# A change to a kernel

A Trainium2 kernel in Tile. Each change is traced through the code before it is run; then its result is given, and at the end why.

## The inputs

From the reference program:

~~~python
D_MODEL = 2048
BATCH = 1
SEQ = 256
DEPTH = 2
N_MIXERS = 2
N_CONV_LAYERS = (DEPTH + 1) // 2
N_DN_LAYERS = DEPTH // 2
CONV_KERNEL = 31
DN_HEAD_K = 128
DN_HEAD_V = 128
DN_NUM_K_HEADS = D_MODEL // DN_HEAD_K
DN_NUM_V_HEADS = 2 * DN_NUM_K_HEADS
DN_KEY_DIM = DN_NUM_K_HEADS * DN_HEAD_K
DN_VALUE_DIM = DN_NUM_V_HEADS * DN_HEAD_V
DN_QKV_DIM = 2 * DN_KEY_DIM + DN_VALUE_DIM
DN_IN_DIM = DN_QKV_DIM + DN_VALUE_DIM + 4 * DN_NUM_V_HEADS
DN_SHORT_CONV = 5
CHUNK = 64
FFN_HIDDEN = ((8 * D_MODEL // 3 + 255) // 256) * 256
RMS_EPS = 1e-6
LN_EPS = 1e-5
kernel_name = "hybrid_conformer_gdn_encoder"
~~~

The reference program's inputs, by name, type and shape:

~~~text
x: float32 [1, 256, 2048]
mix_norm: float32 [2, 2048]
ffn_norm: float32 [2, 2048]
final_norm: float32 [2048]
cv_w_pw1: float32 [1, 2048, 4096]
cv_b_pw1: float32 [1, 4096]
cv_w_dw: float32 [1, 31, 2048]
cv_b_dw: float32 [1, 2048]
cv_ln_g: float32 [1, 2048]
cv_ln_b: float32 [1, 2048]
cv_w_pw2: float32 [1, 2048, 2048]
cv_b_pw2: float32 [1, 2048]
dn_w_in: float32 [1, 2048, 12416]
dn_w_conv: float32 [1, 5, 8192]
dn_a_log: float32 [1, 2, 32]
dn_dt_bias: float32 [1, 2, 32]
dn_norm_w: float32 [1, 128]
dn_w_out: float32 [1, 4096, 2048]
ffn_w_gate_up: float32 [2, 2048, 11264]
ffn_w_down: float32 [2, 5632, 2048]
~~~

## The kernel

This version passes the check below. Parts that the changes do not touch are left out, as marked.

~~~python
from contextlib import ExitStack, nullcontext
import concourse.bass as bass
import concourse.tile as tile
from concourse import mybir
from concourse._compat import with_exitstack
F32 = mybir.dt.float32
F32R = mybir.dt.float32r
AF = mybir.ActivationFunctionType
ALU = mybir.AluOpType
AX = mybir.AxisListType
P = 128
S = 256
D = 2048
KD = D // P
FFN = 5632
KF = FFN // P
NKH = 16
NVH = 32
TAPS = 31
CK = 8
CS = 4
NEG = -1.0e30
PSB = {"lin": 3, "sum": 1, "a": 1, "b": 2, "g": 1}
HP = 550
OUT0 = 26
LAST = 2500
ORDER = "q0 zzz q1 zzzzzzzz q2 v0 q3 zzz v1 q4 v2 q5 zzz v3 q6 v4 q7 zzz v5 v6 zzzz v7 zzzzzzzz".split()
LAG = 6
STEP = 3
CHAIN = 1200
FIRST = 4
SHIFTED = 6
NPE = [5] * 12 + [6, 6, 6, 13]
NPOOL = [11] * 12 + [11, 11, 11, 4]
NDIAG = 16
WP = 800
RAW = 3
HI = 4
XB = 6
FIRSTS = 4
PRE = 4
MORE = 2
PAR = {}
_n = 0
for _name, _w in (
    ("mixn", 2 * KD), ("ffnn", 2 * KD), ("finn", KD), ("bpw1", 2 * KD),
    ("bdw", KD), ("lng", KD), ("lnb", KD), ("bpw2", KD), ("wcv", 64 * 5), ("nw", 1),
    ("alog", 1), ("dtb", 1), ("wdw", KD * TAPS),
):
    PAR[_name] = _n
    _n += _w
NPAR = _n
CST = {}
NRES = PAR["wdw"]
_n = 0
for _name, _w in (
    ("ident", P), ("ones", P), ("le", P), ("ge", P), ("lt", P), ("gt", P), ("maskf", P), ("maskb", P),
    ("sel", 16), ("bmask", 4), ("fm", 1), ("bm", 1), ("sgn", 1), ("mhalf", 1),
    ("eps6", 1), ("eps5", 1),
# ... lines 60 to 62 left out
NCST = _n
def fv(ap, off, *dims):
    return bass.AP(ap.tensor, ap.offset + off, [list(ap.ap[0]), *[list(d) for d in dims]])
class Trunk:
    def __init__(self, ctx, tc, x, par, cst, pw1, pw2, win, wout, gu, dn, out):
# ... lines 68 to 70 left out
        nc = self.nc
        pool = lambda name, **kw: ctx.enter_context(tc.tile_pool(name=name, bufs=1, **kw))
        self.cp = pool("const")
        self.wp = pool("weights")
        self.sp = pool("small")
        self.xp = pool("acts")
        self.ps = pool("psum", space=bass.MemoryType.PSUM)
        self.uid = 0
        self.pending = None
        self.tasks = None
        self.ahead = self.more = None
        self.split_ahead = []
        self.turn = False
        self.parts, self.nsplit = None, 0
        self.cst = self.cp.tile([P, NCST], F32, name="cst_sb")
        self.par = self.cp.tile([P, NRES], F32, name="par_sb")
        self.dram = pool("scratch", space=bass.MemoryType.DRAM)
        self.h_d = self.dram.tile([P, KD, S], F32, name="h_d")
    def new_h(self):
        self.hs = ExitStack()
        hp = self.hs.enter_context(self.tc.tile_pool(name=self.nm("resid"), bufs=1))
        self.h = [hp.tile([P, S], F32, tag=f"h{k}", name=self.nm(f"h{k}")) for k in range(KD)]
    def load_h(self, src, a=0, b=KD):
        for k in range(a, b):
            self.nc.sync.dma_start(self.h[k], src[:, k, :])
    def load_first(self, srcs):
        nc = self.nc
        raws = [self.raw_tile() for _ in range(2 * len(srcs))]
        part = lambda c, a, b: [
            nc.sync.dma_start(raws[c // CK * len(srcs) + i][:, (a + c % CK) * P : (b + c % CK) * P],
                              s[:, (c + a) * P : (c + b) * P]) for i, s in enumerate(srcs)]
        self.load_h(self.x, 0, 1)
        nc.scalar.dma_start(self.par, self.par_d[:, :NRES])
        part(0, 0, CS)
        self.load_h(self.x, 1, CS)
        part(CS, 0, CS)
        self.load_h(self.x, CS, CK)
        part(CK, 0, CK)
        self.load_h(self.x, CK, KD)
        nc.sync.dma_start(self.cst, self.cst_d)
        self.ahead = [raws[: len(srcs)], raws[len(srcs) :]]
    def free_h(self):
        self.hs.close()
    def nm(self, base):
        self.uid += 1
        return f"{base}_{self.uid}"
    def c(self, name, i=0, n=None):
        w = n if n is not None else 1
        return self.cst[:, CST[name] + i : CST[name] + i + w]
    def mat(self, name):
        return self.cst[:, CST[name] : CST[name] + P]
    def p(self, name, i=0):
        return self.par[:, PAR[name] + i : PAR[name] + i + 1]
    def raw_tile(self):
        self.turn = not self.turn
        pool = self.more if self.more is not None and self.turn else self.wp
        return pool.tile([P, CK * P], F32, tag="raw", bufs=RAW, name=self.nm("raw"))
    def raw_weights(self, src, k0, n):
        raw = self.raw_tile()
        self.raw_dma = self.nc.sync.dma_start(raw[:, : n * P], src[:, k0 * P : (k0 + n) * P])
        return raw
    def halves(self, raw, i, n, pool=None):
        nc = self.nc
        r = raw[:, i * P : (i + n) * P]
        self.nsplit += 1
        bufs = XB if pool else HI
        if self.parts is not None and self.nsplit % 3 == 0:
            pool, bufs = self.parts, MORE
        hi, lo = ((pool or self.wp).tile([P, CS * P], F32R, tag=t, bufs=bufs, name=self.nm(t))[:, : n * P] for t in ("hi", "lo"))
        with self.tc.high_priority(WP):
            nc.scalar.copy(hi, r)
            nc.vector.tensor_tensor(lo, r, hi.bitcast(F32), op=ALU.subtract)
        return [(hi[:, x * P : (x + 1) * P], lo[:, x * P : (x + 1) * P]) for x in range(n)]
    def products(self, srcs, kt, acts, wide=False, tags=("lin",), pool=None, order=None):
        nc = self.nc
        order = order or range(kt)
        accs = [self.ps.tile([P, 512], F32, tag=t, bufs=PSB[t], name=self.nm("acc")) for t in tags]
        for k0 in range(0, kt, CK):
            n = min(CK, kt - k0)
            raws = self.ahead.pop(0) if self.ahead else [self.raw_weights(s, k0, n) for s in srcs]
            for i in range(0, n, CS):
                m = min(CS, n - i)
                ws = [self.split_ahead.pop(0) if self.split_ahead else self.halves(r, i, m, pool) for r in raws]
                for x in range(k0 + i, k0 + i + m):
                    k = order[x]
                    a = acts[k]
                    first, last = x == 0, x == kt - 1
                    for acc, w in zip(accs, ws):
                        hi, lo = w[k - k0 - i]
                        if wide:
                            if not first:
                                nc.tensor.matmul(acc[:, S:], lo, a[:, :S], start=False, stop=False)
                            nc.tensor.matmul(acc, hi, a, start=first, stop=last)
                            if first:
                                nc.tensor.matmul(acc[:, S:], lo, a[:, :S], start=False, stop=False)
                        else:
                            nc.tensor.matmul(acc[:, :S], hi, a[:, :S], start=first, stop=False)
                            nc.tensor.matmul(acc[:, :S], hi, a[:, S:], start=False, stop=False)
                            nc.tensor.matmul(acc[:, :S], lo, a[:, :S], start=False, stop=last)
                if self.tasks is not None:
                    self.step()
        if self.pending is not None:
            with self.tc.high_priority(HP):
                self.rstd = self.pending()
            self.pending = None
        return [(acc[:, :S], acc[:, S:]) if wide else acc[:, :S] for acc in accs]
    def spawn(self, task):
        self.tasks.append([self.now, task])
    def step(self):
        self.now += 1
        for t in list(self.tasks):
            if t[0] <= self.now:
                with self.tc.high_priority(CHAIN):
                    n = next(t[1], None)
                if n is None:
                    self.tasks.remove(t)
                else:
                    t[0] = self.now + n
    def linear(self, src, kt, acts, wide=False):
        return self.products([src], kt, acts, wide)[0]
    def split(self, dst, src, eng=None):
        nc = self.nc
        nc.scalar.copy(dst[:, :S], src)
        (eng or nc.vector).tensor_tensor(dst[:, S:], src, dst[:, :S].bitcast(F32), op=ALU.subtract)
    def norm_begin(self):
        self.ss = self.sp.tile([P, S], F32, tag="ss", bufs=2, name=self.nm("ss"))
        self.ss_n = 0
        self.xs = [None] * KD
    def norm_tile(self, k, wname, wi, prep=True, first=None):
# ... lines 200 to 202 left out
        if prep:
            xs = self.xp.tile([P, 2 * S], F32R, tag=f"xs{k}", name=self.nm(f"xs{k}"))
# ... lines 205 to 212 left out
        if self.ss_n:
            sq = (first or self.sp).tile([P, S], F32, tag="m" if first else "sq", bufs=4 if first else 1, name=self.nm("sq"))
        last = not prep and k == KD - 1
# ... lines 216 to 218 left out
        else:
            (nc.vector if last else nc.gpsimd).tensor_tensor(sq, h, h, op=ALU.mult)
        self.rest = sq if last else None
        if last:
            self.warm(AF.Sqrt, self.ss)
        elif self.ss_n:
            (nc.vector if first else nc.gpsimd).tensor_tensor(self.ss, self.ss, sq, op=ALU.add)
        self.ss_n += 1
    def token_sum(self, *ts):
        acc = self.ps.tile([P, S], F32, tag="sum", bufs=PSB["sum"], name=self.nm("tsum"))
        for n, t in enumerate(ts):
            self.nc.tensor.matmul(acc, self.mat("ones"), t, start=(n == 0), stop=(n == len(ts) - 1))
        return acc
    def warm(self, func, after):
        t = self.sp.tile([P, 1], F32, tag="warm", bufs=1, name=self.nm("warm"))
        self.nc.scalar.activation(t, after[:, :1], func)
    def rsqrt(self, src, scale, eps, then=None, out=None):
        nc = self.nc
        r = self.sp.tile([P, S], F32, tag="rstd", bufs=2, name=self.nm("rstd"))
        nc.scalar.activation(r, src, AF.Sqrt, scale=scale, bias=eps)
        if then is not None:
            self.warm(then, r)
        out = r if out is None else out
        nc.vector.reciprocal(out, r)
        return out
    def norm_end(self):
        ss = [self.ss] if self.rest is None else [self.ss, self.rest]
        self.pending = lambda: self.rsqrt(self.token_sum(*ss), 1.0 / D, self.c("eps6"))
    def conv_module(self, next_norm):
        nc, tc, sp = self.nc, self.tc, self.sp
        self.new_h()
        self.load_first([self.pw1[0], self.pw1[KD]])
        with tc.tile_pool(name="conv", bufs=1, reuse_waits="tile") as cv:
            self.norm_begin()
            with tc.high_priority(HP):
                for k in range(KD):
                    self.norm_tile(k, "mixn", 0, first=cv)
            self.norm_end()
            xs = self.xs
            new = lambda tag, bufs: cv.tile([P, S], F32, tag=tag, bufs=bufs, name=self.nm(tag))
            half = TAPS // 2
            wdw = cv.tile([P, KD * TAPS], F32, name="wdw")
            nc.sync.dma_start(wdw, self.par_d[:, NRES:])
            ups = []
            for i in range(4):
                up = cv.tile([P, S + 2 * half], F32, name=f"up{i}")
                nc.gpsimd.memset(up[:, :half], 0.0)
                nc.gpsimd.memset(up[:, half + S :], 0.0)
                ups.append(up)
            us, ds = [], []
            shift = None
            sums = {}
            def add(key, t, n, last):
                if n == 0:
                    tag = "a" if key == "s1" else "sum"
                    sums[key] = self.ps.tile([P, S], F32, tag=tag, bufs=PSB[tag], name=self.nm(key))
                nc.tensor.matmul(sums[key], self.mat("ones"), t, start=(n == 0), stop=last)
            def second(j):
                d = us[j]
                if j < SHIFTED:
                    nc.gpsimd.tensor_tensor(d, d, shift, op=ALU.subtract)
                if j >= FIRST:
                    add("s1", d, j - FIRST, j == KD - 1)
                sq = new("lsq", 2)
                self.sq_done = nc.scalar.activation(sq, d, AF.Square)
                add("s2", sq, j, j == KD - 1)
                ds.append(d)
            for j in range(KD):
                if j == 0:
                    pa, pg = self.products([self.pw1[j], self.pw1[KD + j]], KD, xs, tags=("lin", "lin"))
                else:
                    pa = self.linear(self.pw1[j], KD, xs)
                rstd = self.rstd
                ta, tg = new("ta", 2), new("tg", 2)
                up = ups[j % 4]
                u = up[:, half : half + S]
# ... lines 295 to 297 left out
                with tc.high_priority(LAST if j == KD - 1 else 0):
                    nc.vector.tensor_tensor(tg, pg, rstd, op=ALU.mult)
                    nc.scalar.activation(tg, tg, AF.Sigmoid, bias=self.p("bpw1", KD + j))
                    nc.vector.scalar_tensor_tensor(u, ta, self.p("bpw1", j), tg, op0=ALU.add, op1=ALU.mult)
                    w = lambda t: wdw[:, j * TAPS + t : j * TAPS + t + 1]
                    x = lambda t: up[:, t : t + S]
                    acc = new(f"a{j}", 1)
                    npe, npool = NPE[j], NPOOL[j]
                    own = None
                    if j == KD - 1:
                        own = self.ps.tile([P, S], F32, tag="b", bufs=PSB["b"], name=self.nm("own"))
                    diags = []
                    for t in range(2, 2 + npe):
                        g = cv.tile([P, P], F32, tag="diag", bufs=NDIAG, name=self.nm("diag"))
                        nc.scalar.activation(g, self.mat("ident"), AF.Copy, scale=w(t))
                        diags.append(g)
                    r = [self.ps.tile([P, S], F32, tag=g, bufs=PSB[g], name=self.nm("r")) for g in ("b", "g")]
                    for n, g in enumerate(diags):
                        nc.tensor.matmul(r[0], g, x(2 + n), start=(n == 0), stop=(n == npe - 1))
                    if j < SHIFTED:
                        nc.scalar.activation(r[1], x(1), AF.Copy, scale=w(1))
                    else:
                        nc.vector.scalar_tensor_tensor(r[1], x(1), w(1), shift, op0=ALU.mult, op1=ALU.subtract)
                    nc.scalar.activation(acc, x(0), AF.Identity, scale=w(0), bias=self.p("bdw", j))
                    for t in range(2 + npe, 2 + npe + npool):
                        m = new("m", 4)
                        scaled = nc.scalar.activation(m, x(t), AF.Copy, scale=w(t))
                        nc.gpsimd.tensor_tensor(acc, acc, m, op=ALU.add)
                    rs = (own, r[1]) if own else r
                    for n, t in enumerate(range(2 + npe + npool, TAPS)):
                        o = rs[n % 2]
                        if n == 0 and own:
                            nc.vector.tensor_scalar(o, x(t), w(t), None, op0=ALU.mult)
                        else:
                            nc.vector.scalar_tensor_tensor(o, x(t), w(t), o, op0=ALU.mult, op1=ALU.add)
                    if own:
                        self.more = cv
                        with tc.issue_after(self.raw_dma.ins):
                            raws = [self.raw_weights(self.pw2[c], 0, CK) for c in range(FIRSTS)]
                        pre = [None] * FIRSTS
                        def highs(c):
                            r = raws[c][:, : CS * P]
                            hi, lo = (cv.tile([P, CS * P], F32R, tag=t, bufs=XB, name=self.nm(t)) for t in ("hi", "lo"))
                            nc.scalar.copy(hi, r)
                            pre[c] = (r, hi, lo)
                        def weights(c, after):
                            r, hi, lo = pre[c]
                            with tc.issue_after(after.ins):
                                nc.vector.tensor_tensor(lo, r, hi.bitcast(F32), op=ALU.subtract)
                            pre[c] = [(hi[:, x * P : (x + 1) * P], lo[:, x * P : (x + 1) * P]) for x in range(CS)]
                        with tc.issue_after(scaled.ins):
                            for c in range(PRE):
                                highs(c)
                    if own:
                        part = new("part", 1)
                        nc.vector.tensor_copy(part, own)
                        for o in (r[1], r[0]):
                            t = nc.vector.tensor_tensor(part, o, part, op=ALU.add)
                        weights(0, t)
                        t = nc.vector.tensor_tensor(acc, acc, part, op=ALU.add)
                        weights(1, t)
                        weights(2, t)
                    else:
                        for o in r:
                            nc.vector.tensor_tensor(acc, acc, o, op=ALU.add)
                us.append(acc)
                if j < FIRST:
                    add("s1", acc, j, j == FIRST - 1)
                if j == KD - 1:
                    self.warm(AF.Sqrt, tg)
                if j == FIRST - 1:
                    shift = new("shift", 1)
                    nc.scalar.activation(shift, sums["s1"], AF.Copy, scale=1.0 / (FIRST * P))
                    for i in range(FIRST):
                        second(i)
                elif j >= FIRST:
                    second(j)
            dm, dq, var = new("dm", 1), new("dq", 1), new("var", 1)
            lr, ml = (self.ps.tile([P, S], F32, tag="b", bufs=PSB["b"], name=self.nm("ln")) for _ in range(2))
            order = range(KD)
            ys = [cv.tile([P, 2 * S], F32R, tag=f"y{j}", name=self.nm("y")) for j in order]
            with tc.high_priority(HP), tc.manual_schedule(engines={mybir.EngineType.DVE, mybir.EngineType.Activation}):
                nc.vector.tensor_scalar(dm, sums["s1"], 1.0 / D, None, op0=ALU.mult)
                nc.scalar.activation(dq, sums["s1"], AF.Square, scale=1.0 / D)
                known = nc.vector.scalar_tensor_tensor(var, sums["s2"], 1.0 / D, dq, op0=ALU.mult, op1=ALU.subtract)
                rt = self.sp.tile([P, S], F32, tag="rstd", bufs=2, name=self.nm("rstd"))
                nc.scalar.activation(rt, var, AF.Sqrt, scale=1.0, bias=self.c("eps5"))
                self.warm(AF.Silu, rt)
                nc.vector.reciprocal(lr, rt)
                nc.vector.tensor_tensor(ml, dm, lr, op=ALU.mult)
                for n in range(KD + 4):
                    if n < KD:
                        nc.vector.tensor_tensor(ds[n], ds[n], lr, op=ALU.mult)
                    if 0 <= n - 1 < KD:
                        d = ds[n - 1]
                        ml_done = nc.vector.tensor_tensor(d, d, ml, op=ALU.subtract)
                        ml_done = ml_done if n < 5 else ml_kept
                        ml_kept = ml_done
                        nc.scalar.activation(d, d, AF.Silu, scale=self.p("lng", n - 1), bias=self.p("lnb", n - 1))
                    if 0 <= n - 2 < KD:
                        nc.scalar.copy(ys[n - 2][:, :S], ds[n - 2])
                    if 0 <= n - 4 < KD:
                        y = ys[n - 4]
                        nc.vector.tensor_tensor(y[:, S:], ds[n - 4], y[:, :S].bitcast(F32), op=ALU.subtract)
            self.norm_begin()
            weights(3, known)
            with tc.issue_after(ml_done.ins):
                self.ahead, self.split_ahead = [raws], pre[:PRE]
                first = self.products(self.pw2[:FIRSTS], KD, ys, wide=True, tags=("lin", "lin", "lin", "g", "a")[:FIRSTS], pool=cv, order=order)
            self.more = None
            self.turn = False
            for j in range(KD):
                a0, a1 = first[j] if j < FIRSTS else self.linear(self.pw2[j], KD, ys, wide=True)
                nc.vector.scalar_tensor_tensor(
                    self.h[j], a0, self.p("bpw2", j), self.h[j], op0=ALU.add, op1=ALU.add)
                nc.vector.tensor_tensor(self.h[j], a1, self.h[j], op=ALU.add)
                self.norm_tile(j, *next_norm)
            self.norm_end()
    def ffn(self, layer, next_norm, prep=True, store=False):
        nc, tc, sp = self.nc, self.tc, self.sp
        xs = self.xs
        with tc.tile_pool(name=f"ffn{layer}", bufs=1, reuse_waits="tile") as fp:
            hid = []
            for j in range(KF):
                self.more = fp if j > 1 else None
                new = lambda tag: fp.tile([P, S], F32, tag=tag, bufs=2, name=self.nm(tag))
                g0, g1 = self.linear(self.gu[layer, j], KD, xs, wide=True)
                rstd = self.rstd
                tg, tu, hf = new("tg"), new("tu"), new("hf")
                nc.scalar.copy(tg, g1)
                nc.vector.tensor_tensor(tg, g0, tg, op=ALU.add)
                nc.vector.tensor_tensor(tg, tg, rstd, op=ALU.mult)
                nc.scalar.activation(tg, tg, AF.Silu)
                nc.gpsimd.tensor_tensor(tg, tg, rstd, op=ALU.mult)
                u0, u1 = self.linear(self.gu[layer, KF + j], KD, xs, wide=True)
                nc.scalar.copy(tu, u1)
                nc.vector.tensor_tensor(tu, u0, tu, op=ALU.add)
                nc.vector.tensor_tensor(hf, tu, tg, op=ALU.mult)
                hs = fp.tile([P, 2 * S], F32R, tag=f"hs{j}", name=self.nm("hs"))
                self.split(hs, hf)
                hid.append(hs)
            self.norm_begin()
            for j in range(KD):
                for acc in self.linear(self.dn[layer, j], KF, hid, wide=True):
                    nc.vector.tensor_tensor(self.h[j], acc, self.h[j], op=ALU.add)
                if store:
                    nc.sync.dma_start(self.h_d[:, j, :], self.h[j])
                self.norm_tile(j, *next_norm, prep=prep)
            self.more = None
            self.norm_end()
    def deltanet(self, next_norm):
# ... lines 449 to 451 left out
        self.c_d = dram.tile([NVH, 2 * S], F32, name="c_d")
        self.a_d = [dram.tile([P, 1024], F32, name=f"a_d{v}") for v in range(NVH)]
        self.z_d = [dram.tile([P, S], F32, name=f"z_d{v}") for v in range(NVH)]
        self.y_d = [dram.tile([P, S], F32, name=f"y_d{v}") for v in range(NVH)]
        G = NKH // 2
        with (tc.tile_pool(name="dn0", bufs=1, reuse_waits="tile") as d0,
              tc.tile_pool(name="dn1", bufs=1, reuse_waits="tile") as d1):
# ... lines 459 to 462 left out
            self.v, self.gated, self.inv, self.rt, self.heads_done = {}, 0, {}, {}, [False] * G
            xd = {}
            for what in ORDER:
                n = int(what[1:]) if what[0] in "qv" else 0
                if what[0] == "q":
                    self.dn_qk(n, xd)
                elif what[0] == "v":
                    for i in range(4 * n, 4 * n + 4):
# ... lines 471 to 481 left out
        with (tc.tile_pool(name="out0", bufs=1, reuse_waits="tile") as o0,
              tc.tile_pool(name="out1", bufs=1, reuse_waits="tile") as o1):
            ys = []
            for v in range(NVH):
                y = o0.tile([P, S], F32, tag="y", bufs=4, name=self.nm("y"))
                nc.sync.dma_start(y, self.y_d[v])
                t = (o0 if v < OUT0 else o1).tile([P, 2 * S], F32R, tag=f"ys{v}", name=self.nm("ys"))
                self.split(t, y)
                ys.append(t)
            self.norm_begin()
            first = self.products(self.wout[:3], NVH, ys, wide=True, tags=("lin", "lin", "lin"))
            for j in range(KD):
                for acc in first[j] if j < 3 else self.linear(self.wout[j], NVH, ys, wide=True):
                    nc.vector.tensor_tensor(self.h[j], acc, self.h[j], op=ALU.add)
                self.norm_tile(j, *next_norm)
            self.norm_end()
    DN = {
        "t": (S, 2), "u": (S, 2), "th": (S, 2), "s2": (S, 3), "qk": (S, 4), "sq": (S, 2), "kk": (4 * P, 1), "kq": (4 * P, 1),
        "cb": (2 * S, 2), "e": (768, 2), "am": (1024, 2), "ar": (1024, 2), "zr": (S, 4), "xd": (16 * P, 2),
        "w0": (1024, 1), "pd": (1024, 1), "F": (256, 1), "pb": (16 * P, 2), "z32": (8 * P, 1), "z64": (8 * P, 1), "bl": (8 * 64, 1),
        "w1s": (S, 2), "w2s": (S, 2), "rx": (S, 2), "ot": (S, 4), "on": (S, 2), "v": (S, 6),
        "stk": (1024, 1), "tri": (1024, 1), "na": (1, 1), "nwh": (1, 1), "dg": (128, 1), "cr": (64, 1),
        "os": (8, 2), "rt": (24, 4), "rs": (S, 1),
    }
    EARLY = {"stk", "tri", "z32", "z64", "bl", "xd", "w0", "pd", "F", "cb", "e", "am", "kk", "kq", "qk", "rs", "sq"}
    def d(self, tag, rows=P):
        n, bufs = self.DN[tag]
        pool = self.d0 if tag in self.EARLY else self.d1
        return pool.tile([rows, n], F32, tag=tag, bufs=bufs, name=self.nm(tag))
    def pst(self, tag, rows=P):
        n, bufs = S if tag in ("b", "sum") else 4 * P, PSB[tag]
        return self.ps.tile([rows, n], F32, tag=tag, bufs=bufs, name=self.nm("ps" + tag))
    def dn_setup(self):
        nc = self.nc
        self.filled = False
        self.S, self.T = self.d("stk"), self.d("tri")
# ... lines 518 to 527 left out
    def dn_gates(self):
        nc = self.nc
        V = nc.vector
        acc = self.linear(self.win[96], KD, self.xs)
        y, e, r, s, m, q = self.d("t"), self.d("u"), self.d("th"), self.d("s2"), self.d("th"), self.d("s2")
        V.tensor_tensor(y, acc, self.rstd, op=ALU.mult)
        V.tensor_scalar(y, y, self.c("sgn"), self.p("dtb"), op0=ALU.mult, op1=ALU.add)
        V.scalar_tensor_tensor(e, y, -1.0, y, op0=ALU.mult, op1=ALU.max)
        nc.scalar.activation(e, e, AF.Exp, scale=-1.0)
        V.tensor_scalar(m, y, 0.0, None, op0=ALU.max)
        V.tensor_scalar(r, e, 2.0, None, op0=ALU.add)
# ... lines 539 to 548 left out
        for b in range(2):
            nc.tensor.transpose(tp[:, b * P : (b + 1) * P], m[:, b * P : (b + 1) * P], self.mat("ident"))
        gt = self.d("v")
        nc.scalar.copy(gt, tp)
        gt = gt.rearrange("p (b r) -> p b r", b=2)
        mats = (self.mat("le"), self.mat("ge"))
        ct = self.pst("b")
        for d in range(2):
# ... lines 557 to 579 left out
        acc = self.linear(self.win[n], KD, self.xs)
        t, u = self.d("t"), self.d("u")
        w = lambda i: self.p("wcv", n * 5 + i)
        nc.vector.tensor_tensor(t, acc, self.rstd, op=ALU.mult)
        nc.scalar.activation(u, t, AF.Copy, scale=w(2))
# ... lines 585 to 590 left out
    def silu2(self, u, tag):
        nc = self.nc
        th, s2 = self.d("th"), self.d(tag)
        nc.scalar.activation(th, u, AF.Tanh, scale=0.5)
        nc.vector.scalar_tensor_tensor(s2, th, 1.0, u, op0=ALU.add, op1=ALU.mult)
        return s2
    def dn_qk(self, g, xd):
        nc = self.nc
        act, sqs = [], []
        self.spawn(self.dn_norm(g, act, sqs, xd))
        for r in range(4):
            s2 = self.short_conv((r % 2) * NKH + 2 * g + r // 2)
            sq = self.d("sq")
            nc.scalar.activation(sq, s2, AF.Square)
            act.append(s2)
            sqs.append((self.now, sq))
    def dn_norm(self, g, act, sqs, xd):
        nc = self.nc
        ss = None
# ... lines 610 to 638 left out
    def dn_front(self, g, qk, xds):
        nc = self.nc
        xd = xds[g] = self.d("xd")
        for h in range(2):
# ... lines 643 to 655 left out
            for w in range(2):
# ... lines 657 to 679 left out
                nc.sync.dma_start(self.a_d[v], a)
    def dn_fill(self, x, xd):
        while self.filled:
            yield 1
        self.filled = x == 1
        for q in range(4):
            pr = slice(32 * q, 32 * q + 32)
            for d in range(2):
                blocks = fv(xd[pr], d * 8 * P + 32 * q, (2 * P, 4), (P, 2), (1, 32))
                self.nc.scalar.activation(fv(self.S[pr], 32 * (16 * x + 2 * d), (128, 4), (32, 2), (1, 32)), blocks, AF.Copy, scale=-1.0)
            yield 1
    def dn_lanes(self, inv):
        nc = self.nc
        V, S, T = nc.vector, self.S, self.T
# ... lines 694 to 696 left out
        def turned(dst, src):
            for a in range(0, 32, 8):
                nc.scalar.activation(nt(dst, a, 8), tr(src, a, 8), AF.Copy, scale=bm)
# ... lines 700 to 705 left out
        at = lambda r, c: c * 32 + r
        R = S
        V.tensor_copy(fv(T, at(0, 1), (66, 16)), fv(L, at(0, 1), (66, 16)))
        F = self.d("F")
# ... lines 710 to 720 left out
        for s in (4, 8, 16):
            for p in range(16 // s):
                b = 2 * s * p
                F = self.d("F")
# ... lines 725 to 750 left out
    def dn_inverse(self, x, xd, tt, tb):
        nc = self.nc
        V, A = nc.vector, nc.scalar
        z32, z64, bl, pb = self.z32, self.z64, self.bl, self.pb[x]
        rows = lambda a, n: slice(32 * a, 32 * (a + n))
        copy = lambda dst, src: A.copy(dst, src)
# ... lines 757 to 770 left out
        def each(lhs, rhs, n, es=range(8)):
            o = self.pst("a")
            for m, e in enumerate(es):
                nc.tensor.matmul(o[:, m * n : (m + 1) * n], lhs[:, e * P : (e + 1) * P], rhs(e), start=True, stop=True)
            return o
# ... lines 776 to 793 left out
        for h in range(2):
            o = each(z64, lambda e: fv(pb, (4 * (e // 2) + e % 2) * P + 64, (2 * P - 64, 2), (1, 64)), P, range(4 * h, 4 * h + 4))
            for d in range(2):
                r = rows(2 * d, 2)
                V.tensor_copy(pbv(r, d, 64 * (1 - d), 64, 2 * h, 2), fv(o[r], 64 * d, (2 * P, 2), (P, 2), (1, 64)))
            yield STEP
    def dn_heads(self, g):
        nc = self.nc
        blk = lambda t, m: t[:, m * P : (m + 1) * P]
        while g not in self.inv or (g and not self.heads_done[g - 1]) or any(4 * g + i not in self.v for i in range(4)):
            yield 1
        pb, rt = self.inv.pop(g), self.rt.pop(g)
        ot, os = [None] * 4, self.d("os")
        def two(terms):
            o = self.pst("b")
            for b, (l, r) in enumerate(terms):
                nc.tensor.matmul(blk(o, b), l, r, start=True, stop=True)
            return o
        def head(i):
            v = self.v.pop(4 * g + i)
            inv = lambda m: blk(pb, 4 * i + m)
            ar = self.d("ar")
            nc.sync.dma_start(ar, self.a_d[4 * g + i])
            w1, w2, rx = self.d("w1s"), self.d("w2s"), self.d("rx")
            nc.scalar.copy(w1, two(((inv(0), blk(v, 0)), (inv(3), blk(v, 1)))))
            yield
            o = two(((blk(ar, 7), blk(w1, 1)), (blk(ar, 6), blk(w1, 0))))
            nc.vector.tensor_tensor(rx, v, o[:, :S], op=ALU.subtract)
            yield
            nc.scalar.copy(w2, two(((inv(2), blk(rx, 0)), (inv(1), blk(rx, 1)))))
            yield
            fa, ba, fb, bb = blk(w1, 0), blk(w2, 0), blk(w2, 1), blk(w1, 1)
            o = self.pst("b")
            for b, terms in ((0, ((1, fa), (3, ba), (5, bb))), (1, ((0, fa), (2, fb), (4, bb)))):
                for n, (l, r) in enumerate(terms):
                    nc.tensor.matmul(blk(o, b), blk(ar, l), r, start=(n == 0), stop=(n == 2))
            t = self.d("ot")
            nc.scalar.copy(t, o[:, :S])
            for b in range(2):
                nc.scalar.activation(blk(o, b), blk(t, b), AF.Square, accum_out=os[:, 2 * i + b : 2 * i + b + 1])
            ot[i] = t
            yield
        for h in range(2):
            for _ in zip(head(2 * h), head(2 * h + 1)):
                yield STEP
        self.heads_done[g] = True
        osv, rq = fv(os, 0, (4, 2), (2, 2), (1, 2)), fv(rt, 8, (2, 2), (0, 2), (4, 2))
        nc.vector.tensor_tensor(osv, osv, rq, op=ALU.mult)
        nc.vector.tensor_tensor(osv, osv, rq, op=ALU.mult)
        nc.vector.tensor_scalar(os, os, P ** -2.0, self.c("eps6"), op0=ALU.mult, op1=ALU.add)
        nc.gpsimd.tensor_tensor(os, os, self.c("mhalf").broadcast_to([P, 8]), op=ALU.pow)
        nc.vector.tensor_tensor(osv, osv, rq, op=ALU.mult)
        for i in range(4):
            for b in range(2):
                nc.scalar.activation(blk(ot[i], b), blk(ot[i], b), AF.Copy, scale=os[:, 2 * i + b : 2 * i + b + 1])
        zs = []
        for i in range(4):
            while self.gated <= 4 * g + i:
                yield 1
            zs.append(self.d("zr"))
            nc.sync.dma_start(zs[i], self.z_d[4 * g + i])
        yield STEP + 1
        for i in range(4):
            tp = self.pst("b")
            for b in range(2):
                nc.tensor.transpose(blk(tp, b), blk(ot[i], b), self.mat("ident"))
            on = self.d("on")
            nc.scalar.activation(on, tp, AF.Copy, scale=self.nwh)
            z = zs[i]
            nc.vector.tensor_tensor(z, on, z, op=ALU.mult)
            nc.sync.dma_start(self.y_d[4 * g + i], z)
            yield 1
    def dn_v(self, n):
        self.spawn(self.dn_turn(n, self.short_conv(2 * NKH + n), self.now + LAG))
    def dn_turn(self, n, s2, at):
        nc = self.nc
        while self.now < at or n // 4 not in self.rt:
            yield 1
        tp = self.pst("g")
        for b in range(2):
            nc.tensor.transpose(tp[:, b * P : (b + 1) * P], s2[:, b * P : (b + 1) * P], self.mat("ident"))
        v, rt = self.d("v"), self.rt[n // 4]
        for b in range(2):
            c = slice(b * P, (b + 1) * P)
            i = 16 + 4 * b + n % 4 // 2 * 2 + 1
            nc.scalar.activation(v[:, c], tp[:, c], AF.Copy, scale=rt[:, i : i + 1])
        self.v[n] = v
    def dn_gate(self, n):
        nc = self.nc
        acc = self.linear(self.win[64 + n], KD, self.xs)
        z = self.d("t")
        nc.vector.tensor_tensor(z, acc, self.rstd, op=ALU.mult)
        nc.sync.dma_start(self.z_d[n], self.silu2(z, "s2"))
    def finish(self):
        nc = self.nc
        for k in range(KD):
            nc.scalar.activation(self.h[k], self.h[k], AF.Copy, scale=self.p("finn", k))
        own = self.ps.tile([P, S], F32, tag="b", bufs=PSB["b"], name=self.nm("own"))
        ss = [self.ss, self.rest]
        self.rsqrt(self.token_sum(*ss), 1.0 / D, self.c("eps6"), None, own)
        rstd = self.sp.tile([P, S], F32, tag="rstd", bufs=2, name=self.nm("rstd"))
        nc.scalar.copy(rstd, own)
        for k in range(KD):
            o = self.h[k]
            if k % 4 == 1:
                nc.gpsimd.tensor_tensor(o, o, rstd, op=ALU.mult)
            else:
                nc.vector.tensor_tensor(o, o, own, op=ALU.mult)
            (nc.sync if k % 2 else nc.scalar).dma_start(self.out[:, k, :], o)
        self.free_h()
@with_exitstack
def trunk_kernel(ctx: ExitStack, tc: tile.TileContext, x, par, cst, pw1, pw2, win, wout, gu, dn, out):
    t = Trunk(ctx, tc, x, par, cst, pw1, pw2, win, wout, gu, dn, out)
    t.conv_module(("ffnn", 0))
    t.ffn(0, ("mixn", KD), store=True)
    t.deltanet(("ffnn", KD))
    t.ffn(1, ("finn", 0), prep=False)
    t.finish()
def constants():
# ... lines 913 to 915 left out
    a, b = i[:, None], i[None, :]
    put = lambda name, v: c.__setitem__((slice(None), slice(CST[name], CST[name] + v.shape[1])), v)
    put("ident", (a == b) * np.float32(1))
    put("ones", np.ones((P, P), np.float32))
# ... lines 920 to 930 left out
    put("sel", np.tile(np.eye(4, dtype=np.float32).reshape(1, 16), (P, 1)))
# ... lines 932 to 962 left out
def kernel(**inputs):
# ... lines 964 to 968 left out
    args = [
        nc.dram_tensor(f"in_{n}", a.shape, mybir.dt.from_np(a.dtype), kind="ExternalInput").ap()
        for n, a in arrays.items()
    ]
    args.append(nc.dram_tensor("out_0", (P, KD, S), F32, kind="ExternalOutput").ap())
# ... lines 974 to 979 left out
~~~

## The check

Each version is built for the chip and then run in the instruction-level simulator with its race detector on. The run must end, and the outputs must be finite and agree with the reference within bounds. A version can fail by a data race, a semaphore race, a deadlock, NaN or inf, wrong values, a read of memory that it has not written, or a refusal by the build. The simulator fills memory that was never written with NaN and refuses most reads of bytes that still belong to an earlier tile. Tile gives a tile its slot at its first write; tiles of one tag take their slots in the order in which the code first writes them, while other ready work may be reordered; a deadlock over slots is found when the kernel is built. The race detector takes semaphore waits and drains, with what follows from them, as order. Queue order serves between TensorE's matmuls and transposes, except in the row-tile case below; on another engine it does not order a compute instruction's write after an earlier compute instruction's read, whatever the distance. It also counts as data races, when nothing orders them, two engines on one PSUM bank and 32-partition quadrant, reads included; two matmuls from different row tiles of one tiling mode into one bank and quadrant; and two Pool instructions in which different Q7 cores both read or both write the same 16 partitions, the cores being counted from each operand's start partition. A wait on an engine's compute instruction covers its earlier compute instructions. Most reads of SBUF or PSUM bytes last written under another tensor's name are refused, padding included.

## Change 1, to the kernel above

~~~diff
--- before.py
+++ after.py
@@ -30,15 +30,16 @@
 CHAIN = 1200
 FIRST = 4
 SHIFTED = 6
-NPE = [5] * 12 + [6, 6, 6, 13]
-NPOOL = [11] * 12 + [11, 11, 11, 4]
+NPE = [5] * 12 + [6, 6, 6, 12]
+NPOOL = [11] * 12 + [11, 11, 11, 6]
 NDIAG = 16
 WP = 800
 RAW = 3
 HI = 4
-XB = 6
-FIRSTS = 4
-PRE = 4
+XB = 7
+FIRSTS = 5
+PRE = 5
+FILL = 26
 MORE = 2
 PAR = {}
 _n = 0
@@ -80,6 +81,7 @@
         self.tasks = None
         self.ahead = self.more = None
         self.split_ahead = []
+        self.more_raw, self.five = RAW, None
         self.turn = False
         self.parts, self.nsplit = None, 0
         self.cst = self.cp.tile([P, NCST], F32, name="cst_sb")
@@ -123,8 +125,11 @@
         return self.par[:, PAR[name] + i : PAR[name] + i + 1]
     def raw_tile(self):
         self.turn = not self.turn
+        if self.five is not None:
+            self.turn = self.five % 5 in (1, 3)
+            self.five += 1
         pool = self.more if self.more is not None and self.turn else self.wp
-        return pool.tile([P, CK * P], F32, tag="raw", bufs=RAW, name=self.nm("raw"))
+        return pool.tile([P, CK * P], F32, tag="raw", bufs=self.more_raw if pool is self.more else RAW, name=self.nm("raw"))
     def raw_weights(self, src, k0, n):
         raw = self.raw_tile()
         self.raw_dma = self.nc.sync.dma_start(raw[:, : n * P], src[:, k0 * P : (k0 + n) * P])
@@ -272,7 +277,7 @@
                 if n == 0:
                     tag = "a" if key == "s1" else "sum"
                     sums[key] = self.ps.tile([P, S], F32, tag=tag, bufs=PSB[tag], name=self.nm(key))
-                nc.tensor.matmul(sums[key], self.mat("ones"), t, start=(n == 0), stop=last)
+                self.summed = nc.tensor.matmul(sums[key], self.mat("ones"), t, start=(n == 0), stop=last)
             def second(j):
                 d = us[j]
                 if j < SHIFTED:
@@ -331,7 +336,7 @@
                         else:
                             nc.vector.scalar_tensor_tensor(o, x(t), w(t), o, op0=ALU.mult, op1=ALU.add)
                     if own:
-                        self.more = cv
+                        self.more, self.five, self.more_raw = cv, 0, 2
                         with tc.issue_after(self.raw_dma.ins):
                             raws = [self.raw_weights(self.pw2[c], 0, CK) for c in range(FIRSTS)]
                         pre = [None] * FIRSTS
@@ -340,31 +345,30 @@
                             hi, lo = (cv.tile([P, CS * P], F32R, tag=t, bufs=XB, name=self.nm(t)) for t in ("hi", "lo"))
                             nc.scalar.copy(hi, r)
                             pre[c] = (r, hi, lo)
-                        def weights(c, after):
+                            return hi
+                        def weights(c, after=None):
                             r, hi, lo = pre[c]
-                            with tc.issue_after(after.ins):
+                            with tc.issue_after(after.ins) if after else nullcontext():
                                 nc.vector.tensor_tensor(lo, r, hi.bitcast(F32), op=ALU.subtract)
                             pre[c] = [(hi[:, x * P : (x + 1) * P], lo[:, x * P : (x + 1) * P]) for x in range(CS)]
                         with tc.issue_after(scaled.ins):
+                            self.warm(AF.Sqrt, tg)
                             for c in range(PRE):
-                                highs(c)
+                                pre_hi = highs(c)
                     if own:
                         part = new("part", 1)
                         nc.vector.tensor_copy(part, own)
                         for o in (r[1], r[0]):
-                            t = nc.vector.tensor_tensor(part, o, part, op=ALU.add)
+                            nc.vector.tensor_tensor(part, o, part, op=ALU.add)
+                        t = nc.vector.tensor_tensor(acc, acc, part, op=ALU.add)
                         weights(0, t)
-                        t = nc.vector.tensor_tensor(acc, acc, part, op=ALU.add)
                         weights(1, t)
-                        weights(2, t)
                     else:
                         for o in r:
                             nc.vector.tensor_tensor(acc, acc, o, op=ALU.add)
                 us.append(acc)
                 if j < FIRST:
                     add("s1", acc, j, j == FIRST - 1)
-                if j == KD - 1:
-                    self.warm(AF.Sqrt, tg)
                 if j == FIRST - 1:
                     shift = new("shift", 1)
                     nc.scalar.activation(shift, sums["s1"], AF.Copy, scale=1.0 / (FIRST * P))
@@ -372,6 +376,10 @@
                         second(i)
                 elif j >= FIRST:
                     second(j)
+            idle = self.ps.tile([P, 512], F32, tag="lin", bufs=PSB["lin"], name=self.nm("idle"))
+            with tc.issue_after(self.summed.ins):
+                for n in range(FILL):
+                    nc.tensor.matmul(idle, pre_hi[:, :P], pre_hi, start=True, stop=True)
             dm, dq, var = new("dm", 1), new("dq", 1), new("var", 1)
             lr, ml = (self.ps.tile([P, S], F32, tag="b", bufs=PSB["b"], name=self.nm("ln")) for _ in range(2))
             order = range(KD)
@@ -383,28 +391,38 @@
                 rt = self.sp.tile([P, S], F32, tag="rstd", bufs=2, name=self.nm("rstd"))
                 nc.scalar.activation(rt, var, AF.Sqrt, scale=1.0, bias=self.c("eps5"))
                 self.warm(AF.Silu, rt)
+                weights(2)
                 nc.vector.reciprocal(lr, rt)
                 nc.vector.tensor_tensor(ml, dm, lr, op=ALU.mult)
-                for n in range(KD + 4):
+                mul = lambda n: n < KD and nc.vector.tensor_tensor(ds[n], ds[n], lr, op=ALU.mult)
+                def sub(n):
                     if n < KD:
-                        nc.vector.tensor_tensor(ds[n], ds[n], lr, op=ALU.mult)
-                    if 0 <= n - 1 < KD:
-                        d = ds[n - 1]
-                        ml_done = nc.vector.tensor_tensor(d, d, ml, op=ALU.subtract)
-                        ml_done = ml_done if n < 5 else ml_kept
-                        ml_kept = ml_done
-                        nc.scalar.activation(d, d, AF.Silu, scale=self.p("lng", n - 1), bias=self.p("lnb", n - 1))
-                    if 0 <= n - 2 < KD:
-                        nc.scalar.copy(ys[n - 2][:, :S], ds[n - 2])
-                    if 0 <= n - 4 < KD:
-                        y = ys[n - 4]
-                        nc.vector.tensor_tensor(y[:, S:], ds[n - 4], y[:, :S].bitcast(F32), op=ALU.subtract)
+                        self.begun = nc.vector.tensor_tensor(ds[n], ds[n], ml, op=ALU.subtract)
+                        nc.scalar.activation(ds[n], ds[n], AF.Silu, scale=self.p("lng", n), bias=self.p("lnb", n))
+                        nc.scalar.copy(ys[n][:, :S], ds[n])
+                def low(n):
+                    nc.vector.tensor_tensor(ys[n][:, S:], ds[n], ys[n][:, :S].bitcast(F32), op=ALU.subtract)
+                mul(0)
+                sub(0)
+                mul(1)
+                sub(1)
+                weights(3)
+                low(0)
+                mul(2)
+                sub(2)
+                weights(4)
+                low(1)
+                for n in range(2, KD):
+                    mul(n + 1)
+                    sub(n + 1)
+                    low(n)
+                    if n == 2:
+                        begun = self.begun
             self.norm_begin()
-            weights(3, known)
-            with tc.issue_after(ml_done.ins):
+            with tc.issue_after(begun.ins):
                 self.ahead, self.split_ahead = [raws], pre[:PRE]
                 first = self.products(self.pw2[:FIRSTS], KD, ys, wide=True, tags=("lin", "lin", "lin", "g", "a")[:FIRSTS], pool=cv, order=order)
-            self.more = None
+            self.more, self.more_raw, self.five = None, RAW, None
             self.turn = False
             for j in range(KD):
                 a0, a1 = first[j] if j < FIRSTS else self.linear(self.pw2[j], KD, ys, wide=True)
@@ -497,7 +515,7 @@
             self.norm_end()
     DN = {
         "t": (S, 2), "u": (S, 2), "th": (S, 2), "s2": (S, 3), "qk": (S, 4), "sq": (S, 2), "kk": (4 * P, 1), "kq": (4 * P, 1),
-        "cb": (2 * S, 2), "e": (768, 2), "am": (1024, 2), "ar": (1024, 2), "zr": (S, 4), "xd": (16 * P, 2),
+        "cb": (2 * S, 2), "e": (768, 2), "am": (1024, 2), "ar": (1024, 2), "zr": (S, 1), "xd": (16 * P, 2),
         "w0": (1024, 1), "pd": (1024, 1), "F": (256, 1), "pb": (16 * P, 2), "z32": (8 * P, 1), "z64": (8 * P, 1), "bl": (8 * 64, 1),
         "w1s": (S, 2), "w2s": (S, 2), "rx": (S, 2), "ot": (S, 4), "on": (S, 2), "v": (S, 6),
         "stk": (1024, 1), "tri": (1024, 1), "na": (1, 1), "nwh": (1, 1), "dg": (128, 1), "cr": (64, 1),
@@ -846,20 +864,17 @@
         for i in range(4):
             for b in range(2):
                 nc.scalar.activation(blk(ot[i], b), blk(ot[i], b), AF.Copy, scale=os[:, 2 * i + b : 2 * i + b + 1])
-        zs = []
+        yield STEP + 1
         for i in range(4):
             while self.gated <= 4 * g + i:
                 yield 1
-            zs.append(self.d("zr"))
-            nc.sync.dma_start(zs[i], self.z_d[4 * g + i])
-        yield STEP + 1
-        for i in range(4):
             tp = self.pst("b")
             for b in range(2):
                 nc.tensor.transpose(blk(tp, b), blk(ot[i], b), self.mat("ident"))
             on = self.d("on")
             nc.scalar.activation(on, tp, AF.Copy, scale=self.nwh)
-            z = zs[i]
+            z = self.d("zr")
+            nc.sync.dma_start(z, self.z_d[4 * g + i])
             nc.vector.tensor_tensor(z, on, z, op=ALU.mult)
             nc.sync.dma_start(self.y_d[4 * g + i], z)
             yield 1
~~~

### Trace

1. Hunks in order.
   - Constants: the last channel tile takes NPE 12 and NPOOL 6. XB is 7, FIRSTS and PRE are 5, and FILL is 26.
   - `raw_tile`: `five` picks the pool by index, and `more_raw` sets the slots of tag "raw" in `self.more`.
   - `add` records `self.summed`.
   - j = 15: five raws. The Sqrt `warm` moves under `issue_after(scaled.ins)`, `highs` returns hi, and `weights` may take no edge.
   - `idle`: a "lin" PSUM tile gets 26 matmuls.
   - LayerNorm block: a new DVE/ACT order, with `weights(2..4)` inside it.
   - `products` takes five accumulators, the last on tag "a".
   - "zr" goes from 4 slots to 1, and the z load moves beside its use.

2. Taps at j = 15. Diagonals cover `range(2, 14)` and Pool taps `range(14, 20)`. The last loop covers `range(20, 31)`, 11 taps. With taps 0 and 1 that makes 31, none twice. Twelve diagonals fit NDIAG 16. `stop=(n == npe - 1)` ends at n = 11. In the last loop n = 0 goes to `own` by `tensor_scalar`, which is its first write; n = 1 adds to `r[1]`, already written by tap 1. No tap is lost.

3. Do the raw slots hold? `self.five % 5 in (1, 3)` gives wp, cv, wp, cv, wp for raws 0 to 4: three in `wp` (bufs RAW = 3) and two in `cv` (bufs 2). For k0 = 8, `five` runs 5 to 9 with the same pattern. Each new raw waits for its predecessor, whose last reader is `halves(r, 4, 4)` at i = 4. That is traced earlier and needs nothing from the new DMA. Before this point `self.more` is None, so `pool is self.more` is false and RAW is used. Afterwards `self.more, self.more_raw, self.five = None, RAW, None` restores the ffn pools.

4. Space in `cv`: hi and lo gain one slot each of 512 × 4 = 2048 bytes, so +4096. "raw" loses one slot of 1024 × 4 = 4096. The net is 0. "zr" shrinks by 3 KiB and no new SBUF tag appears.

5. hi/lo slots. Pre-splits take 5 of 7. At i = 4 the five `halves` take slots 5 and 6, then wait for the hi and lo of splits 0 to 2. Those are freed by the matmuls for x = 0..3, which need ys[0..3] and the five splits, and the accumulators' PSUM slots. Are lo tiles first written out of order? `weights(0)` and `weights(1)` come at j = 15, `weights(2)`, `(3)`, `(4)` in the block, then `halves`. This is both index order and code order. The DVE part of `halves` is tied behind `begun`, the subtract of `sub(3)` captured at n = 2, which follows `weights(4)`. No edge points backward.

6. Does `weights` read bytes that are not there? `r, hi, lo = pre[c]` was set by `highs(c)` for c in `range(PRE)` = 0..4. The hi comes from `nc.scalar.copy(hi, r)`, and r from the DMA of 1024 columns. hi and lo are whole 512-column tiles. All five entries of `pre` become lists before `products` pops them, five for five raws. `nullcontext` is in the imports.

7. The moved `warm(AF.Sqrt, tg)` reads `tg[:, :1]`, written by the Sigmoid of j = 15. The edge to `scaled` is on the same engine and goes to an earlier instruction. Tag "warm" has one slot, and its later Silu use follows in code order.

8. `idle`: `matmul(idle, pre_hi[:, :P], pre_hi, start=True, stop=True)` has a 128×128 stationary and a 128×512 moving operand, both F32R and both written by hi copy 4. The output is 512 fp32, one bank, the limit the Trainium skill states in its PSUM page. Every matmul starts fresh, so no stale bits matter. The slot comes from "lin" (3 slots) after earlier pa/pg tiles are read. Nobody reads `idle`, so it is free after its last matmul. The next "lin" writer is again TensorE, and its `first` matmul has start=True over the full 512 columns. `summed` is the final s2 matmul of j = 15 and needs nothing from idle.

9. The fifth accumulator uses tag "a", one bank, held by the second `s1`. Readers of `s1` are `dm` (DVE) and `dq` (ACT), at the head of the block; neither depends on `products`. It is freed by j = 4's adds. Tag "g" held `r[1]` of j = 15, whose last reader is the part add. In wide mode x = 0 writes `acc` with start before adding lo into `acc[:, S:]`, so the bits are set first.

10. LayerNorm order by hand. mul0 sub0 mul1 sub1 w3 low0 mul2 sub2 w4 low1; then n = 2: mul3 sub3 low2; n = 8: mul9 sub9 low8; n = 15: mul(16) and sub(16) do nothing, then low15. Each of 0..15 gets mul, sub and low once. ACT order is Silu(n), copy(n) for rising n, each needing only sub(n). low(n) needs copy(n), queued on ACT before anything that waits on low(n). Could the two fixed orders lock? DVE waits only for ACT entries at a lower or equal n; ACT entry n waits only for DVE sub(n), which precedes low(n). No cycle. `weights(2)` waits for hi copy 2, which needs its DMA and slot and stands behind `scaled`, an earlier instruction. The DVE operands ds (SBUF) with lr or ml (PSUM) keep one PSUM input each; the lr and ml banks are used by DVE alone here.

11. The final accumulate: `part` gets own, r[1], r[0], then acc adds part; `weights(0, t)` and `weights(1, t)` follow t, an earlier DVE instruction. Same sum as before, one PSUM operand per add.

12. "zr" with one slot. First use: load z from z_d, multiply, store to y_d, with no yield between. Tile i+1's load waits for tile i's store, traced earlier. Two groups cannot interleave inside that stretch. Is z_d written first? `while self.gated <= 4 * g + i: yield 1` still precedes the load, and the tile tracks the z_d store. Where `gated` is raised is left out, but the test is the same.

13. Do the later transposes hold "ot" (4 slots) longer, against group g+1's heads? If the gates are open, transposes start 4 steps after `heads_done`, then one a step, as before. If the gate is late by W, the old start was W + 4; the new one is at most max(4, W) + i plus the gate of that i. Never later than the old one, so group g+1 finds the slots no later. tp ("b") is freed by the copy into `on`, which is freed by the multiply, whose z chain only points backward.

14. Weighing: no fault followed. The riskiest new access is the "a" accumulator taking the s1 bank, closed by the slot release after `dm` and `dq`, which depend on nothing in `products`. Next is the lo ordering, closed by index order and `issue_after(begun.ins)`. The forecast is a pass, with residual doubt over the scheduler's handling of the manual block.

Verdict before the run: it passes the check (chance of passing: 85 in 100).

### Result

The version passed the check.

## Why change 1 passed

A near version deadlocked:

~~~text
DeadlockException: Deadlock detected!
Tile raw_827_3998 (needed by I-3999, InstDMACopy from kernel.py::132) is waiting for a slot of tag 'raw' of pool 'conv' (bufs=2); all of that tag's slots are held by raw_823_3990, raw_825_3994.
Tile acc_857_4158 (needed by I-4165, InstMatmult from kernel.py::165) is waiting for a slot of tag 'lin' of pool 'psum' (bufs=3); all of that tag's slots are held by acc_808_3885, acc_809_3886, acc_810_3887.
Tile raw_876_4246 (needed by I-4247, InstDMACopy from kernel.py::132) is waiting for a slot of tag 'raw' of pool 'weights' (bufs=3); all of that tag's slots are held by raw_824_3992, raw_826_3996, raw_871_4220.
[cut]
~~~

From that version to this one (the hunks that bear on the fault; 3 others are left out):

~~~diff
--- before.py
+++ after.py
@@ -82,5 +82,5 @@
         self.ahead = self.more = None
         self.split_ahead = []
-        self.more_raw = RAW
+        self.more_raw, self.five = RAW, None
         self.turn = False
         self.parts, self.nsplit = None, 0
@@ -126,4 +126,7 @@
     def raw_tile(self):
         self.turn = not self.turn
+        if self.five is not None:
+            self.turn = self.five % 5 in (1, 3)
+            self.five += 1
         pool = self.more if self.more is not None and self.turn else self.wp
         return pool.tile([P, CK * P], F32, tag="raw", bufs=self.more_raw if pool is self.more else RAW, name=self.nm("raw"))
@@ -334,5 +337,5 @@
                             nc.vector.scalar_tensor_tensor(o, x(t), w(t), o, op0=ALU.mult, op1=ALU.add)
                     if own:
-                        self.more, self.turn, self.more_raw = cv, True, 2
+                        self.more, self.five, self.more_raw = cv, 0, 2
                         with tc.issue_after(self.raw_dma.ins):
                             raws = [self.raw_weights(self.pw2[c], 0, CK) for c in range(FIRSTS)]
~~~

The place most easily broken is the raw slots. `products` works on five raws per K block: the first five come ready made through `self.ahead`, the second five from one list, `[self.raw_weights(s, k0, n) for s in srcs]`. It holds `wp` at RAW = 3 and `cv` at `more_raw` = 2. `self.turn = self.five % 5 in (1, 3)` restarts the pattern with each batch: indices 0 to 4 and 5 to 9 both give wp, cv, wp, cv, wp, exactly three and two.

The near version only toggled. Starting from `self.turn` True, the first batch is wp, cv, wp, cv, wp. Five is odd, so the second is cv, wp, cv, wp, cv. The message fits this: raw_823 and raw_825 hold the two `conv` slots, raw_824 and raw_826 sit in `weights`, and raw_827, the fifth, waits.

raw_823 is released only after its second `halves`, at i = 4. Those hi/lo tiles come after the first halves of all five raws, raw_827's among them, in first-write order. So raw_827 waits for work that stands behind it. The waits of acc_857 and raw_876 are likely consequences.

The deciding rule, slots taken at first write in code order per tag, comes from the check's statement; the message shows the full slots. The hi/lo part is read from the code.

On a chip. No chip run of this version is shown, and a pass in the simulator leaves that open.

The trace in hindsight. Step 3 decided it: "`five` runs 5 to 9 with the same pattern" recounts correctly. It closed the near version's fault without naming the cycle a bare toggle makes.

Step 9, "It is freed by j = 4's adds", holds of the fifth accumulator and not of the second `s1`: that `s1` is first written at j = 4 and last at j = 15, and is released after `dm` and `dq`. The same step names those readers, so its conclusion stands.

Step 11, "one PSUM operand per add", is false for `acc, acc, part`, which has none; the two `part` adds have one each.

Step 14 ranked the "a" bank riskiest, though the raw split was the tight one. Step 12 left where `gated` is raised unread. The pass settles the doubt over the manual block for this build.

To carry over. When a batch of tiles is split over two pools by an alternating flag, count the slots for the second batch as well as the first: an odd batch size reverses the split unless the index restarts.
